# A change to a kernel

A Trainium2 kernel in raw Bass. Each change is traced through the code before it is run; then its result is given, and at the end why.

## The inputs

From the reference program:

~~~python
D_MODEL = 1024
BATCH = 1
SEQ = 256
DEPTH = 1
CHUNK = 64
EPS = 1e-6
D_MIX = D_MODEL
D_A = D_MIX // 2
A_HEADS = 4
A_HEAD_DIM = D_A // A_HEADS
GMLP_BLOCK = 128
D_B = D_MIX - D_A
B_HEADS = 4
B_KEY_DIM = D_B // B_HEADS
B_VAL_DIM = D_B // B_HEADS
D_BK = B_HEADS * B_KEY_DIM
D_BV = B_HEADS * B_VAL_DIM
D_IN = 2 * D_A + 2 * D_BK + 2 * D_BV
N_GROUPS = 4
EXPERTS_PER_GROUP = 8
N_EXPERTS = N_GROUPS * EXPERTS_PER_GROUP
TOP_K_IN_GROUP = 2
D_EXPERT = D_MODEL // 2
MOE_BLOCK = 256
DEPTH_2 = 2
N_MIXERS = 2
N_NSA_LAYERS = (DEPTH_2 + 1) // 2
N_DIFF_LAYERS = DEPTH_2 // 2
HEAD_DIM = 64
ROPE_DIM = HEAD_DIM // 4
ROPE_THETA = 500000.0
NSA_HEADS = D_MODEL // HEAD_DIM
NSA_GROUPS = 4
NSA_HPG = NSA_HEADS // NSA_GROUPS
CMP_BLOCK = 32
CMP_STRIDE = 16
CMP_HIDDEN = 2 * HEAD_DIM
SEL_BLOCK = 64
SEL_TOPK = 16
WINDOW = 512
NSA_Q_CHUNK = 64
NSA_Q_W = NSA_HEADS * HEAD_DIM
NSA_KV_W = NSA_GROUPS * HEAD_DIM
NSA_IN = NSA_Q_W + 6 * NSA_KV_W + 3 * NSA_HEADS
ATT_BLOCK = 128
def setup_inputs(seed=0):
    out = dict(first_inputs(seed))
    for name, value in second_inputs(seed + 1).items():
        if name != "x":
            out[name + "_2"] = value
    return out
def setup_inputs(seed=0):
    import zlib
    import numpy as np
    out = dict(_drawn_inputs(seed))
    spreads = {}
    factors = {'gmlp_v_gain': 2.845,
     'hgrn_lower_bounds': 5.428,
     'b_group_router': 8.0,
     'b_expert_router': 4.302,
     'ln_mix_g_2': 8.0,
     'ln_mlp_g_2': 2.899,
     'b_ada_2': 2.717,
     'nsa_b_gate_2': 8.0,
     'nsa_q_gain_2': 8.0,
     'nsa_k_gain_2': 8.0,
     'nsa_pe_k_2': 8.0,
     'nsa_pe_v_2': 3.435,
     'diff_q_gain_2': 8.0,
     'diff_k_gain_2': 8.0,
     'diff_lk1_2': 3.779,
     'diff_lq2_2': 8.0,
     'diff_lk2_2': 8.0,
     'diff_subln_g_2': 171.012}
    for name, (base, spread) in spreads.items():
        noise = np.random.default_rng([zlib.crc32(name.encode()), seed]).standard_normal(out[name].shape)
        drawn = base * np.exp(spread * noise) if base else spread * noise
        out[name] = __import__('jax').numpy.asarray(drawn.astype(out[name].dtype))
    for name, factor in factors.items():
        out[name] = (out[name] * factor).astype(out[name].dtype)
    return out
~~~

## The kernel

This version passes the check below. Parts that the changes do not touch are left out, as marked.

~~~python
import math
from contextlib import ExitStack
import concourse.bass as bass
# ... lines 4 to 9 stand in the diff
ALU = mybir.AluOpType
ACT = mybir.ActivationFunctionType
AX = mybir.AxisListType.X
P = 128
D = 1024
KC = D // P
S = 256
NT = S // P
NB = 512
SLAB = KC * NB
SLOTS = 6
EPS = 1e-6
NEG = -1e30
HA = 4
CH = 64
NE = 32
# ... lines 26 to 28 left out
BT = 64
PAIRS = NE // 2
# ... lines 31 to 33 left out
DH = 64
QH = 16
GR = 4
RD = 8
# ... lines 38 to 40 left out
DFF = 4096
MC = DFF // NB
TWO_PI = 2.0 * math.pi
PI1 = 6.28125
PI2 = float(round((TWO_PI - PI1) * 2.0 ** 22)) / 2.0 ** 22
PI3 = TWO_PI - PI1 - PI2
ROUND = 1.5 * 2.0 ** 23
LAM0 = 0.8 - 0.6 * math.exp(-0.3)
ROWS = {}
# ... lines 50 to 57 left out
SLABS = {}
# ... lines 59 to 62 left out
    SLABS[_name] = _at
# ... lines 64 to 69 left out
    def __init__(self, eng, sem, it=None, per=0):
        self.eng, self.sem, self.it, self.per, self.n = eng, sem, it, per, 0
    def value(self):
        return self.n if self.it is None else self.it * self.per + self.n
    def sig(self, ins):
        self.n += 1
        ins.then_inc(self.sem, 1)
    def then(self, ins):
        self.sig(ins)
        self.eng.wait_ge(self.sem, self.value())
class Ring:
    def __init__(self):
        self.n, self.last, self.loads = 0, [0] * SLOTS, [0] * SLOTS
    def take(self, slot):
        free = self.last[slot]
        self.n += 1
        self.last[slot] = self.n
        self.loads[slot] += 1
        return free, self.loads[slot]
    def skip(self, slots, rounds):
        for _ in range(rounds):
            for s in slots:
                self.take(s)
def build(nc, d, out):
    with ExitStack() as ctx:
        def sb(name, shape, dt=F32):
# ... lines 96 to 108 stand in the diff
        ones = sb("ones", [P, P])
        cols = sb("cols", [P, NROWS])
        acol = sb("acol", [P, NADA])
        mod = sb("mod", [P, NADA])
        sel4 = sb("sel4", [P, 1])
        gain_a = sb("gain_a", [P, 4, KC])
        epsc = sb("epsc", [P, 1])
        scrap = sb("scrap", [P, 1])
        ss = sb("ss", [P, 64])
        rms = sb("rms", [P, 64])
        rstd = sb("rstd", [P, 64])
        zb = sb("zb", [P, NB], BF16)
        ps = [ctx.enter_context(nc.psum_tensor(f"bank{i}", [P, NB], F32)) for i in range(8)]
        def view(buf, at, *shape):
            n = math.prod(shape)
            flat = buf
            if len(buf.shape) == 3:
                flat = buf[:, :, :].rearrange("p a b -> p (a b)")
            else:
                flat = buf[:, :]
            v = flat[:, at:at + n]
            if len(shape) == 2:
                return v.rearrange("p (a b) -> p a b", b=shape[1])
            if len(shape) == 3:
                return v.rearrange("p (a b c) -> p a b c", b=shape[1], c=shape[2])
            return v
# ... lines 135 to 179 left out
        sqn = view(work, 0, NT, 1536)
# ... lines 181 to 193 left out
        rt = view(work, 11266, 2, NT * RD)
        kk = view(work, 11298, 2, NT * RD)
# ... lines 196 to 200 left out
        cadd = view(work, 11570, NT, 16)
# ... lines 202 to 204 left out
        qg = view(mixT, 560, DH)
        kg = view(mixT, 624, 3, DH)
        gbc = view(xn, 1024, D)
        rep = view(xn, 0, KC, P)
        dmask = cum[:, 2]
        cm01 = sb("cm01", [P, NT, 16])
        posi = sb("posi", [P, NT], I32)
# ... lines 212 to 217 stand in the diff
        dl = view(work, 11602, 8)
        wr = sb("wr", [P, KC, NG + NE])
        router_b = sb("router_b", [P, NG + NE])
        iota = sb("iota", [P, BT])
        iotai = sb("iotai", [P, BT], I32)
        desc = sb("desc", [P, NE])
        before = sb("before", [P, P])
# ... lines 225 to 231 stand in the diff
        slabs_used = sem("slabs_used")
        const_ready = sem("const_ready")
        pool_step = sem("pool_step")
        dve_step = sem("dve_step")
        act_step = sem("act_step")
        dve_const = sem("dve_const")
        sum_ready = sem("sum_ready")
        rms_ready = sem("rms_ready")
# ... lines 240 to 242 left out
        hT_dve = sem("hT_dve")
        hT_act = sem("hT_act")
# ... lines 245 to 247 left out
        half_psum = sem("half_psum")
        proj_act = sem("proj_act")
        proj_dve = sem("proj_dve")
# ... lines 251 to 281 left out
        router_act = sem("router_act")
        chosen_ready = sem("chosen_ready")
# ... lines 284 to 291 stand in the diff
        rope_act = sem("rope_act")
        rep_ready = sem("rep_ready")
# ... lines 294 to 299 left out
        rows_ready = sem("rows_ready")
# ... lines 301 to 320 left out
        pT_act = sem("pT_act")
        pT_dve = sem("pT_dve")
# ... lines 323 to 332 stand in the diff
        class Pairs:
            def __init__(self, tag, used, used0, landed, landed0, block0):
                self.used, self.used0, self.landed, self.landed0 = used, used0, landed, landed0
# ... lines 336 to 349 left out
                self.scattered = sem(tag + "_scattered")
            def wait_used(self, eng, q, k):
# ... lines 352 to 357 stand in the diff
        ESLOT = (2, 3, 4, 5, 0, 1)
        main = Pairs("main", slabs_used, SLABS["experts"], [landed[s] for s in ESLOT],
                     [16 * walk.loads[s] for s in ESLOT], 0)
        ovf = Pairs("ovf", sem("ovf_used"), 0, [sem(f"ovf_landed{k}") for k in range(6)], [0] * 6, NE)
        NU = 2 * NT * GR
        NUD = 4 * NT
# ... lines 364 to 369 stand in the diff
        def bank_done(eng, name, s, t, half):
            if t == 0:
                eng.wait_ge(half_psum, half + 1)
            else:
                eng.wait_ge(slabs_used, (in_slab(s) if name == "w_in" else SLABS[name] + s) + 1)
        def k_slab(w, n0):
            return w.rearrange("(c p) n -> p c n", p=P)[:, :, n0:n0 + NB]
        def slab(slot):
            return ring[:, slot].rearrange("p (c n) -> p c n", n=NB)
        @block.sync
        def _(sp):
            r = Ring()
            def load(slot, src, dst=None):
                free, _ = r.take(slot)
                if free > 0:
                    sp.wait_ge(slabs_used, free)
                sp.dma_start(slab(slot) if dst is None else dst, src).then_inc(landed[slot], 16)
# ... lines 387 to 397 left out
            for first, last in ((1, 3), (3, 5)):
                with sp.Fori(first, last) as i:
                    for k in range(6):
                        sp.wait_ge(slabs_used, i * 6 + (k - 5))
                        if first == 1:
                            src = mixed_slab(i, k)
                        else:
                            src = ada_ls[1, bass.ds(i * 6 + (k - 18), 1)].rearrange("s p c n -> (s p) c n")
                        sp.dma_start(slab(k), src).then_inc(landed[k], 16)
            r.skip(range(6), 5)
# ... lines 408 to 423 stand in the diff
                with sp.Fori(1, 3) as i:
# ... lines 425 to 434 stand in the diff
            PARTS = ((d["w_gate"], 1), (d["w_up"], 1), (d["w_down"], 2))
            for k in range(6):
                src, dst = expert(PARTS[k // 2][0], k % 2, k, PARTS[k // 2][1])
                load(ESLOT[k], src, dst)
            with sp.Fori(1, PAIRS) as q:
                for k in range(6):
                    src, dst = expert(PARTS[k // 2][0], q * 2 + k % 2, k, PARTS[k // 2][1])
                    main.wait_used(sp, q - 1, k + 1)
                    sp.dma_start(dst, src).then_inc(main.landed[k], 16)
            r.skip(ESLOT, PAIRS - 1)
            with sp.If(any_overflow(sp) > 0):
                for q in range(OVF_PAIRS):
                    e = [sp.value_load(oexp_i[0:1, 2 * q + k:2 * q + k + 1], min_val=0, max_val=NE - 1) for k in range(2)]
                    for k in range(6):
                        src, dst = expert(PARTS[k // 2][0], e[k % 2], k, PARTS[k // 2][1])
                        if q == 0:
                            main.wait_used(sp, PAIRS - 1, k + 1)
                        else:
                            ovf.wait_used(sp, q - 1, k + 1)
                        sp.dma_start(dst, src).then_inc(ovf.landed[k], 16)
                ovf.wait_used(sp, OVF_PAIRS - 1, 6)
            for s in range(5):
                load(NSLOT[s], k_slab(d["nsa_w_in_2"], s * NB))
            cmp_w = ring[:, NSLOT[5]].rearrange("p (w j m) -> p w j m", w=2, m=P)
            load(NSLOT[5], d["nsa_w_ck1_2"].rearrange("(j p) m -> p j m", p=P), cmp_w[:, 0])
            sp.dma_start(cmp_w[:, 1], d["nsa_w_cv1_2"].rearrange("(j p) m -> p j m", p=P)).then_inc(cv1_in, 16)
            for s in range(2):
# ... lines 462 to 470 stand in the diff
            sp.wait_ge(done, 16)
        @block.gpsimd
# ... lines 473 to 512 left out
        def _(act):
# ... lines 514 to 643 left out
            def projections(name, half, parts):
                for s in parts:
                    for t in range(NT):
                        src = ps[(s % 2) * 2 + t]
                        bank_done(act, name, s, t, half + s)
                        w, at = parts[s]
                        if w:
                            step.sig(act.activation(sqn[:, t, at:at + w], src[:, 0:w], ACT.Square))
                        act.activation(proj[:, t, s * NB:(s + 1) * NB], src[:, :], ACT.Copy).then_inc(proj_act, 1)
            def unit_exp(u, nk):
                act.wait_ge(nm_ready, u + 1)
                for i in range(4):
# ... lines 656 to 671 stand in the diff
                    src = ps[gp][DH * o:DH * o + DH, 0:S]
                    act.activation(kz[0:DH, 0, 2 * gp + o], src, ACT.Copy).then_inc(kz_act, 1)
                    act.activation(kz[DH:P, 0, 2 * gp + o, 0:S - 1], src[:, 1:S], ACT.Copy).then_inc(kz_act, 1)
            for w in range(2):
                act.wait_ge(cmp_psum, w + 1)
                step.then(act.activation(pc[:, w:w + 1], ps[4 + w][:, 64:65], ACT.Copy))
                act.activation(hc[:, w], ps[4 + w][:, 0:GR * NCMP], ACT.Silu, bias=pc[:, w:w + 1]).then_inc(cmp_act, 1)
            act.wait_ge(cmp_psum, 3)
            act.activation(kcm[0:GR * NCMP], ps[6][0:GR * NCMP, 0:DH], ACT.Square, accum_out=ss[0:GR * NCMP, 48:49]).then_inc(cmp_act, 1)
# ... lines 681 to 695 left out
            for i in range(NU + 4):
# ... lines 697 to 701 left out
                if 0 <= u < NU:
                    n = u // 2
                    if u % 2 == 0:
                        act.wait_ge(pcT_psum, n + 1)
                        act.activation(pcT[0:NCMP, n % 2], ps[7][0:NCMP, :].rearrange("p (h q) -> p h q", h=4), ACT.Copy).then_inc(pcT_ready, 1)
                    act.wait_ge(pT_psum, u + 1)
                    act.activation(pT[u % 2][0], ps[4][:, :].rearrange("p (h q) -> p h q", h=4), ACT.Copy).then_inc(pT_act, 1)
                u = i - 4
                if u >= 0 and u % 2:
                    n = u // 2
                    t, g = n // GR, n % GR
# ... lines 713 to 728 stand in the diff
                        act.dma_start(lamv[:, k], bc(d[name], DH)).then_inc(diff_in_sem, 16)
                    for k, name in enumerate(("diff_q_gain_2", "diff_k_gain_2")):
# ... lines 731 to 753 stand in the diff
                    act.activation(dqT[w][:, 4 * k:4 * k + 4, 0:P], ps[4 * w + k][:, :].rearrange("p (h q) -> p h q", h=4), ACT.Copy).then_inc(heads_act, 1)
            for i in range(NUD + 4):
# ... lines 756 to 760 left out
                if 0 <= u < NUD:
                    nk = (u // 4 + 1) * P
                    act.wait_ge(pT_psum, NU + u + 1)
                    act.activation(pT[u % 2][0][:, 0:2 * (u // 4 + 1)], ps[4 + u % 2][:, 0:2 * nk].rearrange("p (h q) -> p h q", q=P),
                                   ACT.Copy).then_inc(pT_act, 1)
                u = i - 4
                if u >= 0:
                    t = u // 4
                    act.wait_ge(ot_psum, 8 + u + 1)
                    act.activation(proj[:, t, (u % 4) * S:(u % 4) * S + S], ps[6 + u % 2][:, 0:S], ACT.Copy).then_inc(ot_ready, 1)
# ... lines 771 to 777 stand in the diff
                act.activation(mixT[:, c], ps[c // 2][:, (c % 2) * S:(c % 2) * S + S], ACT.Copy, scale=lamv[:, 1, 0:1]).then_inc(mixT_act, 1)
            mlp(1)
        @block.vector
        def _(v):
            step = Steps(v, dve_step)
            def norm(i):
                v.wait_ge(rms_ready, RMS_NORM[i])
                step.then(v.reciprocal(rstd[:, 0:NT], rms[:, 0:NT]))
                for t in range(NT):
                    v.tensor_scalar(xn[:, t], x[:, t], rstd[:, t:t + 1], None, ALU.mult).then_inc(xn_ready, 1)
            def norm_out(i, gain, bias=None):
                for c in range(0, 4):
                    if c % 2 == 0:
                        v.wait_ge(xnT_psum, 4 * i + (1 if c == 0 else 3))
                    src = ps[4 + c // 2][:, (c % 2) * S:(c % 2) * S + S]
# ... lines 793 to 895 left out
            def bcast(ap, n):
                return ap.unsqueeze(2).to_broadcast([P, ap.shape[1], n])
# ... lines 898 to 1032 left out
            for l in range(2):
                for w, (name, part) in enumerate((("mix", 1), ("mlp", 4))):
# ... lines 1035 to 1056 stand in the diff
                norm(i)
                norm_out(j, lambda c: gain_a[:, 2 * l + which, c:c + 1],
                         lambda c: mod[:, (l * 6 + 3 * which) * KC + c:(l * 6 + 3 * which) * KC + c + 1])
# ... lines 1060 to 1064 left out
            def rope(first, heads):
                h = proj[:, :, first:first + heads * DH].rearrange("p t (h e) -> p t h e", e=DH)
                a, b = h[:, :, :, 0:RD], h[:, :, :, RD:2 * RD]
                w = lambda i: rope_s[:, i, 0:NT * heads * RD].rearrange("p (t h i) -> p t h i", t=NT, i=RD)
                over = lambda ap: ap.unsqueeze(2).to_broadcast([P, NT, heads, RD])
                step.sig(v.tensor_tensor(w(0), a, over(cos), ALU.mult))
                step.sig(v.tensor_tensor(w(1), b, over(sin), ALU.mult))
                step.sig(v.tensor_tensor(w(2), b, over(cos), ALU.mult))
# ... lines 1073 to 1078 stand in the diff
                    step.then(v.tensor_tensor(h, h, bcast(rstd[:, r0 + per * t:r0 + per * t + heads], DH), ALU.mult))
                    step.then(v.tensor_tensor(h, h, gain.unsqueeze(1).to_broadcast([P, heads, DH]), ALU.mult))
            def unit_max(u, nk):
# ... lines 1082 to 1087 left out
                v.wait_ge(dve_step, step.n)
                for k in range(2):
                    b = ps[2 * (u % 2) + k][:, :].rearrange("p (h k) -> p h k", h=2)
# ... lines 1091 to 1096 stand in the diff
                    for t in range(NT):
                        if name:
                            bank_done(v, name, s, t, half + s)
                        a = slice(s * NB, s * NB + NB)
                        step.then(v.tensor_tensor(res[:, s, t], ps[banks(s, t)][:, :], gbc[:, a], ALU.mult))
# ... lines 1102 to 1107 stand in the diff
            v.wait_ge(gl_psum, 1)
            v.tensor_tensor(gl, ps[7][:, 0:NT * 3 * QH].rearrange("p (t n) -> p t n", t=NT),
                            bgl.unsqueeze(1).to_broadcast([P, NT, 3 * QH]), ALU.add).then_inc(gl_dve, 1)
            for gp in range(2):
                v.wait_ge(kz_psum, 3 + gp)
                for o in range(2):
                    src = ps[2 + gp][DH * o:DH * o + DH, 0:S]
                    v.tensor_copy(kz[0:DH, 1, 2 * gp + o], src).then_inc(kz_dve, 1)
# ... lines 1116 to 1129 stand in the diff
            v.wait_ge(cmp_psum, 4)
            v.tensor_copy(vcm[0:NCMP], ps[7][0:NCMP, 0:GR * DH].rearrange("p (g e) -> p g e", e=DH)).then_inc(cmp_dve, 1)
            scaled(1536, GR, 16, 24, kg[:, 1])
            v.wait_ge(rope_act, 1)
            rope_s = view(work, 8192, 4, 256)
            v.wait_ge(cmp_psum, 2)
            rope(1536, GR)
            v.sem_inc(rows_ready, 1)
# ... lines 1138 to 1172 left out
            for o in range(2):
                for t in range(NT):
                    gate = gl[:, t].rearrange("p (h w) -> p h w", w=6)[:, :, 3 * o]
                    at = (o * NT + t) * 8
# ... lines 1177 to 1181 left out
            def unit_weights(u, t, g, br):
# ... lines 1183 to 1189 left out
                v.tensor_tensor(E[u % 3][:, :, 0:nk], E[u % 3][:, :, 0:nk], bcast(s4, nk), ALU.mult).then_inc(p_ready, 1)
            for i in range(NU + 2):
# ... lines 1192 to 1194 left out
                if 0 <= u < NU:
                    unit_weights(u, u // 8, (u // 2) % GR, u % 2)
                u = i - 2
# ... lines 1198 to 1207 stand in the diff
            norm2(5, 4, 1, 0)
            gate_cols(2, 1, 2)
            v.wait_ge(diff_in_sem, 6 * 16)
            for k in range(2):
                step.then(v.tensor_tensor(lamv[:, 2 * k], lamv[:, 2 * k], lamv[:, 2 * k + 1], ALU.mult))
            for k in range(2):
# ... lines 1214 to 1240 stand in the diff
            def diff_weights(u, nk):
                v.wait_ge(e_ready, 4 * (u + 1))
# ... lines 1243 to 1247 left out
                v.wait_ge(dve_step, step.n)
# ... lines 1249 to 1256 left out
            v.wait_ge(sq_act, 2)
            for t in range(NT):
# ... lines 1259 to 1265 stand in the diff
                v.tensor_tensor(o, o, bcast(rstd[:, 8 * t:8 * t + 8], P), ALU.mult).then_inc(orow_ready, 1)
# ... lines 1267 to 1272 stand in the diff
        def _(pe):
            r = Ring()
            step = Steps(pe, pe_step)
            def arrived(slot):
                _, loads = r.take(slot)
                pe.wait_ge(landed[slot], 16 * loads)
# ... lines 1279 to 1286 left out
            def product(bank, lhs, t, slot):
                w = slab(slot)
                for c in range(KC):
                    m = pe.matmul(bank[:, :], lhs[:, c, t * P:t * P + P], w[:, c, :], start=(c == 0), stop=(c == KC - 1))
                return m
# ... lines 1292 to 1310 left out
            def ada(first, last):
                for n in range(first, last):
                    slot = ada_slab(n) % SLOTS
# ... lines 1314 to 1625 left out
            def outputs(u, t, g, br):
# ... lines 1627 to 1637 left out
                for kb in range(t + 1):
                    at = 1792 + 512 * br + g * DH
# ... lines 1640 to 1650 left out
            for s in range(2):
                arrived(NSLOT[s])
                for t in range(NT):
                    product(ps[2 * s + t], mixT, t, NSLOT[s]).then_inc(slabs_used if t else half_psum, 1)
            def mlp(l):
                norm2(4 + 2 * l, 3 + 2 * l)
# ... lines 1657 to 1713 stand in the diff
            pe.wait_ge(proj_act, 26)
            pe.wait_ge(gate_ready, 6)
            for w in range(2):
                pe.wait_ge(rows_ready, 5 + w)
# ... lines 1718 to 1754 left out
            for c in range(KC):
                for t in range(NT):
                    ins = pe.transpose(ps[c // 2][:, (c % 2) * S + t * P:(c % 2) * S + t * P + P], proj[:, t, c * P:c * P + P], ident[:, :])
                if c % 2:
                    ins.then_inc(abT_psum, 1)
# ... lines 1760 to 1768 stand in the diff
        "w_gate", "w_up", "w_down", "final_gain", "c_2", "positions_2", "ln_mix_g_2", "ln_mlp_g_2", "w_ada_2",
        "b_ada_2", "w_mlp_in_2", "w_mlp_out_2", "nsa_w_in_2", "nsa_b_gate_2", "nsa_q_gain_2", "nsa_k_gain_2",
# ... lines 1771 to 1791 left out
~~~

## The check

Each version is built for the chip and then run in the instruction-level simulator with its race detector on. The run must end, and the outputs must be finite and agree with the reference within bounds. A version can fail by a data race, a semaphore race, a deadlock, NaN or inf, wrong values, a read of memory that it has not written, or a refusal by the build. The simulator fills memory that was never written with NaN and refuses most reads of bytes that still belong to an earlier tile.

## Change 1, to the kernel above

~~~diff
--- before.py
+++ after.py
@@ -4,6 +4,7 @@
 import numpy as np
 from concourse import mybir
 F32 = mybir.dt.float32
+F32R = mybir.dt.float32r
 BF16 = mybir.dt.bfloat16
 I32 = mybir.dt.int32
 U32 = mybir.dt.uint32
@@ -96,13 +97,17 @@
             return ctx.enter_context(nc.sbuf_tensor(name, shape, dt))
         def sem(name):
             return ctx.enter_context(nc.semaphore(name))
-        ring = sb("ring", [P, SLOTS, SLAB])
+        def sb_twice(name, shape):
+            at = -(-nc.sbuf_base // 32) * 32
+            buf = sb(name, shape)
+            return buf, nc.alloc_sbuf_tensor_at(name + "_r", shape, F32R, offset=at)
+        ring, ring_r = sb_twice("ring", [P, SLOTS, SLAB])
         x = sb("x", [P, NT, D])
         xn = sb("xn", [P, NT, D])
-        hT = sb("hT", [P, KC, S])
+        hT, hT_r = sb_twice("hT", [P, KC, S])
         proj = sb("proj", [P, NT, 6 * NB])
-        mixT = sb("mixT", [P, KC, S])
-        work = sb("work", [P, 11776])
+        mixT, mixT_r = sb_twice("mixT", [P, KC, S])
+        work, work_r = sb_twice("work", [P, 11776])
         ident = sb("ident", [P, P])
         cum = sb("cum", [P, 3, P])
         same = sb("same", [P, 2])
@@ -212,6 +217,10 @@
         cossin = sb("cossin", [P, 2, NT * RD])
         inv = sb("inv", [P, RD])
         hid = [view(work, 1024 * i, 4, S) for i in range(2)]
+        hid_lo = [view(work_r, 1024 * i, 4, S) for i in range(2)]
+        hid_hi = [view(work, 2048 + 1024 * i, 4, S) for i in range(2)]
+        hid_hi_r = [view(work_r, 2048 + 1024 * i, 4, S) for i in range(2)]
+        h_hi, h_hi_r = mixT, mixT_r
         dqT = [qcT, view(work, 6144, 8, S)]
         dsq = view(work, 8192, NT, 1536)
         lamv = view(work, 11346, 4, DH)
@@ -225,7 +234,7 @@
         posb = sb("posb", [P, BLOCKS + 2, NT])
         cwb = sb("cwb", [P, BLOCKS + 2, NT])
         oexp_i = sb("oexp_i", [P, OVF + 1], I32)
-        RMS_NORM = [1, 4, 5, 6, 9, 10, 13]
+        RMS_NORM = [1, 4, 5, 6, 10, 11, 15]
         x_in = sem("x_in")
         small_in = [sem(f"small_in{i}") for i in range(4)]
         landed = [sem(f"landed{i}") for i in range(SLOTS)]
@@ -284,8 +293,10 @@
         pos_psum = sem("pos_psum")
         blocks_ready = sem("blocks_ready")
         overflow_ready = sem("overflow_ready")
-        MSLOT = (4, 5, 0, 1)
         NSLOT = (2, 3, 4, 5, 0, 1)
+        DSLOT = (4, 5, 0, 1, 2, 3)
+        MSLOT = ((4, 5, 0, 1), (0, 1, 2, 3))
+        HSLOT = ((2, 3), (4, 5))
         cv1_in = sem("cv1_in")
         nsa_in_sem = sem("nsa_small_in")
         rope_dve = sem("rope_dve")
@@ -323,10 +334,16 @@
         ot_psum = sem("ot_psum")
         ot_ready = sem("ot_ready")
         hid_ready = sem("hid_ready")
+        hid_hi_ready = sem("hid_hi_ready")
+        sq_ready = sem("sq_ready")
+        hi_ready = sem("hi_ready")
+        lo_ready = sem("lo_ready")
+        h_hi_ready = sem("h_hi_ready")
+        h_lo_ready = sem("h_lo_ready")
         relu_ready = sem("relu_ready")
         diff_in_sem = sem("diff_small_in")
         res = view(work, 4096, 2, NT, NB)
-        dgain = view(mixT, 0, 2, DH)
+        dgain = view(work, 11610, 2, DH)
         lam_dve = sem("lam_dve")
         lam_act = sem("lam_act")
         orow_ready = sem("orow_ready")
@@ -352,6 +369,23 @@
                 eng.wait_ge(self.used, q * 6 + (self.used0 + k))
             def wait_landed(self, eng, q, k):
                 eng.wait_ge(self.landed[k], q * 16 + (self.landed0[k] + 16))
+        def ring_at(l):
+            w = Ring()
+            w.skip(range(SLOTS), 5)
+            w.skip(range(2), 1)
+            w.skip(ESLOT, PAIRS)
+            w.skip(NSLOT, 1)
+            w.skip(NSLOT[0:2], 1)
+            if l:
+                w.skip(MSLOT[0], 4)
+                w.skip(DSLOT, 1)
+                w.skip(DSLOT[0:2], 1)
+            return w.loads
+        def wait_mlp_slab(eng, l, i, n):
+            slot = MSLOT[l][n % 4]
+            eng.wait_ge(landed[slot], i * 16 + 16 * (ring_at(l)[slot] + 1 + n // 4))
+        def wait_mlp_used(eng, l, i, n):
+            eng.wait_ge(slabs_used, i * 4 + (SLABS[f"mlp{l}"] + n + 1))
         walk = Ring()
         walk.skip(range(SLOTS), 5)
         walk.skip(range(2), 1)
@@ -364,6 +398,8 @@
         OBANK = (5, 0)
         MIXBANK = (4, 5, 2, 3)
         block = ctx.enter_context(nc.Block())
+        def heads(buf, per, first, n):
+            return buf[:, 0:NT * per].rearrange("p (t h) -> p t h", t=NT)[:, :, first:first + n]
         def any_overflow(eng):
             eng.wait_ge(overflow_ready, 1)
             return eng.value_load(oexp_i[0:1, OVF:OVF + 1], min_val=0, max_val=OVF)
@@ -408,16 +444,17 @@
             for s in range(2):
                 load(s, k_slab(d["w_out"], s * NB))
             def mlp_load(l):
+                slots = MSLOT[l]
                 win = d["w_mlp_in_2"][l].rearrange("(c p) (j n) -> j p c n", p=P, n=NB)
                 wout = d["w_mlp_out_2"][l].rearrange("(j c p) n -> j p c n", p=P, c=NB // P)
                 def one(n, j, second):
                     w = wout if second else win
-                    dst = ring[:, MSLOT[n % 4]].rearrange("p (c n) -> p c n", n=D if second else NB)
+                    dst = ring[:, slots[n % 4]].rearrange("p (c n) -> p c n", n=D if second else NB)
                     return dst, w[bass.ds(j, 1)].rearrange("j p c n -> (j p) c n")
                 def fixed(n):
                     k, second = ((n + 1) // 2, n % 2 == 0) if 0 < n < 15 else (0 if n == 0 else 8, n == 15)
                     dst, src = one(n, k - 1 if second else k, second)
-                    load(MSLOT[n % 4], src, dst)
+                    load(slots[n % 4], src, dst)
                 for n in range(4):
                     fixed(n)
                 n0 = r.n - 4
@@ -425,10 +462,12 @@
                     for m in range(4):
                         dst, src = one(m, i * 2 + (-1, 1, 0, 2)[m], m % 2 == 0)
                         sp.wait_ge(slabs_used, i * 4 + (n0 + m - 3))
-                        sp.dma_start(dst, src).then_inc(landed[MSLOT[m]], 16)
-                r.skip(MSLOT, 2)
+                        sp.dma_start(dst, src).then_inc(landed[slots[m]], 16)
+                r.skip(slots, 2)
                 for n in range(12, 16):
                     fixed(n)
+                for k in range(2):
+                    r.last[HSLOT[l][k]] = r.n - 1 + k
             def expert(w, e, k, halves):
                 return (w[bass.ds(e, 1)].rearrange("e (c p) n -> (e p) c n", p=P),
                         ring[:, ESLOT[k]].rearrange("p (c n) -> p c n", n=halves * NB))
@@ -462,9 +501,9 @@
                 load(NSLOT[s], k_slab(d["nsa_w_out_2"], s * NB))
             mlp_load(0)
             for s in range(6):
-                load(NSLOT[s], k_slab(d["diff_w_in_2"], s * NB))
+                load(DSLOT[s], k_slab(d["diff_w_in_2"], s * NB))
             for s in range(2):
-                load(NSLOT[s], k_slab(d["diff_w_out_2"], s * NB))
+                load(DSLOT[s], k_slab(d["diff_w_out_2"], s * NB))
             mlp_load(1)
             sp.wait_ge(x_ready, 28)
             sp.dma_start(out.rearrange("(t p) n -> p t n", p=P), x[:, :, :]).then_inc(done, 16)
@@ -656,16 +695,21 @@
                     src = ps[2 * (u % 2) + i // 2][:, (i % 2) * S:(i % 2) * S + nk]
                     act.activation(E[u % 3][:, i, 0:nk], src, ACT.Exp, bias=nm[:, u % 2, i:i + 1], scale=SCALE,
                                    accum_out=sums[:, u % 2, i:i + 1]).then_inc(e_ready, 1)
-            act.wait_ge(rope_dve, 1)
-            act.activation(cossin[:, :, :], rt, ACT.Sin).then_inc(rope_act, 1)
+            def head_roots(k, per, first, n):
+                act.wait_ge(sum_ready, k)
+                act.activation(heads(rms, per, first, n), heads(ss, per, first, n), ACT.Sqrt, bias=epsc[:, 0:1],
+                               scale=1.0 / DH).then_inc(rms_ready, 1)
             norm2(3, 2, 0, 0)
             projections("nsa_in", 8, {0: (512, 0)})
             gate_rows(0, 4)
-            projections("nsa_in", 8, {1: (512, 512), 3: (256, 1024), 4: (256, 1280)})
+            projections("nsa_in", 8, {1: (512, 512)})
+            head_roots(3, 24, 0, QH)
+            act.wait_ge(rope_dve, 1)
+            act.activation(cossin[:, :, :], rt, ACT.Sin).then_inc(rope_act, 1)
+            projections("nsa_in", 8, {3: (256, 1024), 4: (256, 1280)})
             act.wait_ge(gl_dve, 1)
             act.activation(gl, gl, ACT.Sigmoid).then_inc(gl_ready, 1)
-            act.wait_ge(sum_ready, 3)
-            act.activation(rms[:, 0:48], ss[:, 0:48], ACT.Sqrt, bias=epsc[:, 0:1], scale=1.0 / DH).then_inc(rms_ready, 1)
+            head_roots(4, 24, QH, 2 * GR)
             for gp in range(2):
                 act.wait_ge(kz_psum, gp + 1)
                 for o in range(2):
@@ -713,16 +757,29 @@
                     act.wait_ge(ot_psum, n + 1)
                     act.activation(mixT[:, 2 * g:2 * g + 2, t * P:t * P + P], ps[6][:, 0:S].rearrange("p (j q) -> p j q", j=2),
                                    ACT.Copy).then_inc(ot_ready, 1)
+            def high(l, i, n):
+                src = MSLOT[l][n % 4]
+                wait_mlp_slab(act, l, i, n)
+                if isinstance(i, int) and i * 4 + n < 2:
+                    act.wait_ge(slabs_used, SLABS[f"mlp{l}"] - 1 + n)
+                else:
+                    wait_mlp_used(act, l, i, n - 2)
+                act.activation(ring_r[:, HSLOT[l][n % 2]], ring[:, src], ACT.Copy).then_inc(hi_ready, 1)
             def mlp(l):
+                high(l, 0, 0)
                 norm2(4 + 2 * l, 3 + 2 * l, l, 1)
+                act.wait_ge(hT_act, 4 * (4 + 2 * l))
+                act.activation(h_hi_r[:, 4:KC], hT[:, 4:KC], ACT.Copy).then_inc(h_hi_ready, 1)
+                high(l, 0, 1)
                 def relu2(k, par, first=0):
                     for n in range(2):
                         act.wait_ge(slabs_used, k * 2 + (SLABS[f"mlp{l}"] + first))
                         o = hid[par][:, 2 * n:2 * n + 2]
                         act.activation(o, ps[4 + n][:, :].rearrange("p (m q) -> p m q", m=2), ACT.Relu).then_inc(relu_ready, 1)
                         act.wait_ge(relu_ready, k * 2 + (l * 2 * MC + n + 1))
-                        act.activation(o, o, ACT.Square).then_inc(hid_ready, 1)
+                        act.activation(o, o, ACT.Square).then_inc(sq_ready, 1)
                 relu2(0, 0, 1)
+                high(l, 0, 2)
                 gate_rows(1 + 2 * l, 6)
                 if l == 0:
                     for k, name in enumerate(("diff_lq1_2", "diff_lk1_2", "diff_lq2_2", "diff_lk2_2")):
@@ -731,23 +788,28 @@
                         act.dma_start(dgain[:, k], bc(d[name], DH)).then_inc(diff_in_sem, 16)
                 with act.Fori(0, 3) as i:
                     relu2(i * 2 + 1, 1)
+                    high(l, i, 3)
+                    high(l, i, 4)
                     relu2(i * 2 + 2, 0)
+                    high(l, i, 5)
+                    high(l, i, 6)
                 relu2(7, 1)
+                high(l, 3, 3)
             mlp(0)
             norm2(5, 4, 1, 0)
             projections("diff_in", 15, {0: (512, 0)})
             gate_rows(2, 4)
+            act.wait_ge(lam_dve, 1)
+            act.activation(lamv[:, 0, 0:2], lamv[:, 0, 0:2], ACT.Exp).then_inc(lam_act, 1)
             projections("diff_in", 15, {1: (512, 512)})
+            head_roots(5, 32, 0, QH)
             for s in (2, 3):
                 for t in range(NT):
                     src = ps[(s % 2) * 2 + t]
                     bank_done(act, "diff_in", s, t, 15 + s)
                     step.sig(act.activation(dsq[:, t, (s - 2) * NB:(s - 1) * NB], src[:, :], ACT.Square))
                     act.activation(proj[:, t, s * NB:(s + 1) * NB], src[:, :], ACT.Copy).then_inc(proj_act, 1)
-            act.wait_ge(lam_dve, 1)
-            act.activation(lamv[:, 0, 0:2], lamv[:, 0, 0:2], ACT.Exp).then_inc(lam_act, 1)
-            act.wait_ge(sum_ready, 4)
-            act.activation(rms[:, 0:64], ss[:, 0:64], ACT.Sqrt, bias=epsc[:, 0:1], scale=1.0 / DH).then_inc(rms_ready, 1)
+            head_roots(6, 32, QH, QH)
             for w in range(2):
                 act.wait_ge(heads_psum, 7 + 2 * w)
                 for k in range(2):
@@ -771,7 +833,7 @@
             act.wait_ge(ot_ready, 16)
             for t in range(NT):
                 act.activation(work[:, t * D:(t + 1) * D], proj[:, t, 0:D], ACT.Square).then_inc(sq_act, 1)
-            act.wait_ge(sum_ready, 5)
+            act.wait_ge(sum_ready, 7)
             act.activation(rms[:, 0:16], ss[:, 0:16], ACT.Sqrt, bias=epsc[:, 0:1], scale=1.0 / P).then_inc(rms_ready, 1)
             act.wait_ge(abT_psum, 8)
             for c in range(4, KC):
@@ -1035,22 +1097,6 @@
                     sc = mod[:, (l * 6 + part) * KC:(l * 6 + part + 1) * KC]
                     g = cols[:, ROWS[name] + l * KC:ROWS[name] + (l + 1) * KC]
                     step.sig(v.scalar_tensor_tensor(gain_a[:, 2 * l + w], sc, 1.0, g, ALU.add, ALU.mult))
-            step.sig(v.tensor_scalar(dmask, before[:, :], NEG, None, ALU.mult))
-            step.sig(v.tensor_scalar(cadd, cm01[:, :, :], -1.0, -NEG, ALU.add, ALU.mult))
-            v.wait_ge(nsa_in_sem, 9 * 16)
-            step.then(v.tensor_copy(kk[:, 0, 0:NT], posi[:, :]))
-            step.then(v.tensor_tensor(rt[:, 1].rearrange("p (t i) -> p t i", t=NT), bcast(kk[:, 0, 0:NT], RD),
-                                      inv[:, :].unsqueeze(1).to_broadcast([P, NT, RD]), ALU.mult))
-            step.then(v.tensor_scalar(kk[:, 0], rt[:, 1], 1.0 / TWO_PI, 0.25, ALU.mult, ALU.add))
-            step.then(v.tensor_scalar(kk[:, 1], rt[:, 1], 1.0 / TWO_PI, None, ALU.mult))
-            step.then(v.tensor_scalar(kk, kk, ROUND, None, ALU.add))
-            step.then(v.tensor_scalar(kk, kk, ROUND, None, ALU.subtract))
-            step.then(v.tensor_copy(rt[:, 0], rt[:, 1]))
-            for part in (PI1, PI2, PI3):
-                step.then(v.scalar_tensor_tensor(rt, kk, -part, rt, ALU.mult, ALU.add))
-            step.then(v.tensor_scalar(rt[:, 0], rt[:, 0], math.pi / 2, None, ALU.add))
-            step.then(v.tensor_scalar(rt, rt, 3.1415925, -3.1415925, ALU.min, ALU.max))
-            v.sem_inc(rope_dve, 1)
             cos = cossin[:, 0].rearrange("p (t i) -> p t i", t=NT)
             sin = cossin[:, 1].rearrange("p (t i) -> p t i", t=NT)
             def norm2(i, j, l, which):
@@ -1073,6 +1119,11 @@
                 step.then(v.tensor_tensor(w(3), a, over(sin), ALU.mult))
                 step.sig(v.tensor_tensor(a, w(0), w(1), ALU.subtract))
                 step.then(v.tensor_tensor(b, w(2), w(3), ALU.add))
+            def query_sums(per, sq3):
+                for t in range(NT):
+                    step.sig(v.tensor_reduce(ss[:, per * t:per * t + QH], sq3[:, t, 0:QH * DH].rearrange("p (h e) -> p h e", e=DH), AX, ALU.add))
+                v.wait_ge(dve_step, step.n)
+                v.sem_inc(sum_ready, 1)
             def scaled(first, heads, r0, per, gain):
                 for t in range(NT):
                     h = proj[:, t, first:first + heads * DH].rearrange("p (h e) -> p h e", e=DH)
@@ -1091,6 +1142,10 @@
                     step.sig(v.tensor_reduce(nm[:, u % 2, 2 * k:2 * k + 2], b[:, :, 0:nk], AX, ALU.max))
                 v.wait_ge(dve_step, step.n)
                 v.tensor_scalar(nm[:, u % 2], nm[:, u % 2], -SCALE, None, ALU.mult).then_inc(nm_ready, 1)
+            def low(l, i, n):
+                slot = MSLOT[l][n % 4]
+                v.wait_ge(hi_ready, i * 4 + (16 * l + n + 1))
+                v.tensor_tensor(ring_r[:, slot], ring[:, slot], ring[:, HSLOT[l][n % 2]], ALU.subtract).then_inc(lo_ready, 1)
             def residual(name, half, gate, banks):
                 v.wait_ge(gate_ready, 2 * gate + 2)
                 for s in range(2):
@@ -1102,6 +1157,28 @@
                         v.tensor_tensor(x[:, t, a], x[:, t, a], res[:, s, t], ALU.add).then_inc(x_ready, 1)
             norm2(3, 2, 0, 0)
             gate_cols(0, 0, 2)
+            step.sig(v.tensor_scalar(dmask, before[:, :], NEG, None, ALU.mult))
+            step.sig(v.tensor_scalar(cadd, cm01[:, :, :], -1.0, -NEG, ALU.add, ALU.mult))
+            v.wait_ge(nsa_in_sem, 9 * 16)
+            step.then(v.tensor_copy(kk[:, 0, 0:NT], posi[:, :]))
+            step.then(v.tensor_tensor(rt[:, 1].rearrange("p (t i) -> p t i", t=NT), bcast(kk[:, 0, 0:NT], RD),
+                                      inv[:, :].unsqueeze(1).to_broadcast([P, NT, RD]), ALU.mult))
+            step.then(v.tensor_scalar(kk[:, 0], rt[:, 1], 1.0 / TWO_PI, 0.25, ALU.mult, ALU.add))
+            step.then(v.tensor_scalar(kk[:, 1], rt[:, 1], 1.0 / TWO_PI, None, ALU.mult))
+            step.then(v.tensor_scalar(kk, kk, ROUND, None, ALU.add))
+            step.then(v.tensor_scalar(kk, kk, ROUND, None, ALU.subtract))
+            step.then(v.tensor_copy(rt[:, 0], rt[:, 1]))
+            for part in (PI1, PI2, PI3):
+                step.then(v.scalar_tensor_tensor(rt, kk, -part, rt, ALU.mult, ALU.add))
+            step.then(v.tensor_scalar(rt[:, 0], rt[:, 0], math.pi / 2, None, ALU.add))
+            step.then(v.tensor_scalar(rt, rt, 3.1415925, -3.1415925, ALU.min, ALU.max))
+            v.sem_inc(rope_dve, 1)
+            v.wait_ge(proj_act, 10 + 4)
+            query_sums(24, sqn)
+            v.wait_ge(rms_ready, 7)
+            step.then(v.reciprocal(heads(rstd, 24, 0, QH), heads(rms, 24, 0, QH)))
+            scaled(0, QH, 0, 24, qg)
+            v.sem_inc(rows_ready, 1)
             for t in range(NT):
                 bank_done(v, "nsa_in", 2, t, 10)
                 v.tensor_copy(proj[:, t, 2 * NB:3 * NB], ps[t][:, :]).then_inc(proj_dve, 1)
@@ -1116,14 +1193,12 @@
                     v.tensor_copy(kz[DH:P, 1, 2 * gp + o, 0:S - 1], src[:, 1:S]).then_inc(kz_dve, 1)
             v.wait_ge(proj_act, 10 + 8)
             for t in range(NT):
-                step.sig(v.tensor_reduce(ss[:, 24 * t:24 * t + 24], sqn[:, t].rearrange("p (h e) -> p h e", e=DH), AX, ALU.add))
+                step.sig(v.tensor_reduce(ss[:, 24 * t + QH:24 * t + 24], sqn[:, t, QH * DH:].rearrange("p (h e) -> p h e", e=DH), AX, ALU.add))
             v.wait_ge(dve_step, step.n)
             v.sem_inc(sum_ready, 1)
-            v.wait_ge(rms_ready, 7)
-            step.then(v.reciprocal(rstd[:, 0:48], rms[:, 0:48]))
-            scaled(0, QH, 0, 24, qg)
-            v.sem_inc(rows_ready, 1)
             v.wait_ge(rms_ready, 8)
+            step.then(v.reciprocal(heads(rstd, 24, QH, 2 * GR), heads(rms, 24, QH, 2 * GR)))
+            v.wait_ge(rms_ready, 9)
             G15 = GR * NCMP
             step.then(v.reciprocal(rstd[0:G15, 48:49], rms[0:G15, 48:49]))
             v.scalar_tensor_tensor(kcm[0:G15], ps[6][0:G15, 0:DH], rstd[0:G15, 48:49], kg[0:G15, 0], ALU.mult, ALU.mult).then_inc(cmp_dve, 1)
@@ -1198,10 +1273,35 @@
                 if u >= 8:
                     v.wait_ge(pT_psum, u + 1)
                     v.tensor_copy(pT[u % 2][1], ps[5][:, :].rearrange("p (h q) -> p h q", h=4)).then_inc(pT_dve, 1)
+            low(0, 0, 0)
             residual("nsa_out", 13, 0, lambda s, t: 2 * s + t)
             def mlp(l):
                 norm2(4 + 2 * l, 3 + 2 * l, l, 1)
+                v.wait_ge(hT_dve, 4 * (4 + 2 * l))
+                step.then(v.tensor_copy(h_hi_r[:, 0:4], hT[:, 0:4]))
+                v.tensor_tensor(hT_r[:, 0:4], hT[:, 0:4], h_hi[:, 0:4], ALU.subtract).then_inc(h_lo_ready, 1)
+                v.wait_ge(h_hi_ready, l + 1)
+                v.tensor_tensor(hT_r[:, 4:KC], hT[:, 4:KC], h_hi[:, 4:KC], ALU.subtract).then_inc(h_lo_ready, 1)
                 gate_cols(1 + 2 * l, l, 5)
+                low(l, 0, 1)
+                def hidden_parts(k, par):
+                    for n in range(2):
+                        v.wait_ge(sq_ready, k * 2 + (l * 2 * MC + n + 1))
+                        a = slice(2 * n, 2 * n + 2)
+                        v.tensor_copy(hid_hi_r[par][:, a], hid[par][:, a]).then_inc(hid_hi_ready, 1)
+                        v.wait_ge(hid_hi_ready, k * 2 + (l * 2 * MC + n + 1))
+                        v.tensor_tensor(hid_lo[par][:, a], hid[par][:, a], hid_hi[par][:, a], ALU.subtract).then_inc(hid_ready, 1)
+                hidden_parts(0, 0)
+                low(l, 0, 2)
+                with v.Fori(0, 3) as i:
+                    hidden_parts(i * 2 + 1, 1)
+                    low(l, i, 3)
+                    low(l, i, 4)
+                    hidden_parts(i * 2 + 2, 0)
+                    low(l, i, 5)
+                    low(l, i, 6)
+                hidden_parts(7, 1)
+                low(l, 3, 3)
                 v.wait_ge(slabs_used, SLABS[f"mlp{l}"] + 16)
                 residual(None, 0, 1 + 2 * l, lambda s, t: 2 * t + s)
             mlp(0)
@@ -1214,27 +1314,31 @@
                 step.then(v.tensor_reduce(dl[:, k:k + 1], lamv[:, 2 * k], AX, ALU.add))
             step.then(v.tensor_copy(lamv[:, 0, 0:2], dl[:, 0:2]))
             v.sem_inc(lam_dve, 1)
-            for s in (4, 5):
-                for t in range(NT):
-                    bank_done(v, "diff_in", s, t, 15 + s)
-                    v.tensor_copy(proj[:, t, s * NB:(s + 1) * NB], ps[(s % 2) * 2 + t][:, :]).then_inc(proj_dve, 1)
             v.wait_ge(lam_act, 1)
             step.then(v.tensor_tensor(dl[:, 0:1], lamv[:, 0, 1:2], lamv[:, 0, 0:1], ALU.subtract))
             step.sig(v.tensor_scalar(dl[:, 0:1], dl[:, 0:1], -LAM0, None, ALU.add))
             step.then(v.tensor_scalar(lamv[:, 1, 0:1], cols[:, ROWS["subln"]:ROWS["subln"] + 1], 1.0 - LAM0, None, ALU.mult))
+            rope_s = view(work, 0, 4, 256)
+            def rows_of(w):
+                v.wait_ge(rms_ready, 12 + w)
+                step.then(v.reciprocal(heads(rstd, 32, QH * w, QH), heads(rms, 32, QH * w, QH)))
+                scaled(1024 * w, QH, 16 * w, 32, dgain[:, w])
+                rope(1024 * w, QH)
+                v.sem_inc(rows_ready, 1)
+            v.wait_ge(proj_act, 18 + 4)
+            query_sums(32, sqn)
+            rows_of(0)
             v.wait_ge(proj_act, 18 + 8)
             for t in range(NT):
-                step.sig(v.tensor_reduce(ss[:, 32 * t:32 * t + 16], sqn[:, t, 0:1024].rearrange("p (h e) -> p h e", e=DH), AX, ALU.add))
                 step.sig(v.tensor_reduce(ss[:, 32 * t + 16:32 * t + 32], dsq[:, t, 0:1024].rearrange("p (h e) -> p h e", e=DH), AX, ALU.add))
             v.wait_ge(dve_step, step.n)
             v.sem_inc(sum_ready, 1)
-            v.wait_ge(rms_ready, 11)
-            step.then(v.reciprocal(rstd[:, 0:64], rms[:, 0:64]))
-            rope_s = view(work, 0, 4, 256)
+            rows_of(1)
+            for s in (4, 5):
+                for t in range(NT):
+                    bank_done(v, "diff_in", s, t, 15 + s)
+                    v.tensor_copy(proj[:, t, s * NB:(s + 1) * NB], ps[(s % 2) * 2 + t][:, :]).then_inc(proj_dve, 1)
             for w in range(2):
-                scaled(1024 * w, QH, 16 * w, 32, dgain[:, w])
-                rope(1024 * w, QH)
-                v.sem_inc(rows_ready, 1)
                 v.wait_ge(heads_psum, 8 + 2 * w)
                 for k in range(2):
                     v.tensor_copy(dqT[w][:, 4 * k:4 * k + 4, P:S], ps[4 * w + 2 + k][:, :].rearrange("p (h q) -> p h q", h=4)).then_inc(heads_dve, 1)
@@ -1259,7 +1363,7 @@
                 step.sig(v.tensor_reduce(ss[:, 8 * t:8 * t + 8], work[:, t * D:(t + 1) * D].rearrange("p (h e) -> p h e", e=P), AX, ALU.add))
             v.wait_ge(dve_step, step.n)
             v.sem_inc(sum_ready, 1)
-            v.wait_ge(rms_ready, 12)
+            v.wait_ge(rms_ready, 14)
             step.then(v.reciprocal(rstd[:, 0:16], rms[:, 0:16]))
             for t in range(NT):
                 o = proj[:, t, 0:D].rearrange("p (h e) -> p h e", e=P)
@@ -1267,6 +1371,7 @@
             v.wait_ge(abT_psum, 6)
             for c in range(0, 4):
                 v.tensor_scalar(mixT[:, c], ps[c // 2][:, (c % 2) * S:(c % 2) * S + S], lamv[:, 1, 0:1], None, ALU.mult).then_inc(mixT_dve, 1)
+            low(1, 0, 0)
             residual("diff_out", 21, 2, lambda s, t: 4 + 2 * s + t)
             mlp(1)
         @block.tensor
@@ -1657,57 +1762,54 @@
                 pe.wait_ge(x_ready, 16 + 8 * l)
                 for i in range(4):
                     pe.matmul(ps[i][:, :], zb[:, 0:P], zb[:, :], start=True, stop=True, skip_group_check=True)
-                base = [16 * r.loads[s] for s in MSLOT]
-                def hidden(k, slot):
+                def in_parts(out, hi, lo, rhs_hi, rhs_lo, start, stop):
+                    pe.matmul(out, hi, rhs_hi, start=start, stop=False, skip_group_check=True)
+                    pe.matmul(out, hi, rhs_lo, start=False, stop=False, skip_group_check=True)
+                    return pe.matmul(out, lo, rhs_hi, start=False, stop=stop, skip_group_check=True)
+                def parts_of(n, wide):
+                    return [ring_r[:, slot].rearrange("p (c n) -> p c n", n=wide) for slot in (HSLOT[l][n % 2], MSLOT[l][n % 4])]
+                def hidden(k, i, n):
+                    pe.wait_ge(lo_ready, i * 4 + (16 * l + n + 1))
                     if not isinstance(k, int) or k + l > 0:
-                        pe.wait_ge(hid_ready, k * 2 + l * 2 * MC)
-                    w = slab(slot)
+                        pe.wait_ge(relu_ready, k * 2 + l * 2 * MC)
+                    hi, lo = parts_of(n, NB)
                     for m in range(4):
                         for c in range(KC):
-                            ins = pe.matmul(ps[4 + m // 2][:, (m % 2) * S:(m % 2) * S + S], w[:, c, m * P:m * P + P], hT[:, c],
-                                            start=(c == 0), stop=(c == KC - 1))
+                            ins = in_parts(ps[4 + m // 2][:, (m % 2) * S:(m % 2) * S + S], hi[:, c, m * P:m * P + P],
+                                           lo[:, c, m * P:m * P + P], h_hi_r[:, c], hT_r[:, c], c == 0, c == KC - 1)
                     ins.then_inc(slabs_used, 1)
-                def output(k, par, slot):
+                def output(k, par, i, n):
                     pe.wait_ge(hid_ready, k * 2 + (l * 2 * MC + 2))
-                    w = ring[:, slot].rearrange("p (c n) -> p c n", n=D)
+                    pe.wait_ge(lo_ready, i * 4 + (16 * l + n + 1))
+                    hi, lo = parts_of(n, D)
                     for t in range(NT):
-                        for n in range(2):
+                        for b in range(2):
+                            a = slice(b * NB, b * NB + NB)
                             for c in range(4):
-                                ins = pe.matmul(ps[2 * t + n][:, :], hid[par][:, c, t * P:t * P + P], w[:, c, n * NB:n * NB + NB],
-                                                start=False, stop=(c == 3), skip_group_check=True)
+                                ins = in_parts(ps[2 * t + b][:, :], hid_hi_r[par][:, c, t * P:t * P + P], hid_lo[par][:, c, t * P:t * P + P],
+                                               hi[:, c, a], lo[:, c, a], False, c == 3)
                     ins.then_inc(slabs_used, 1)
-                def wait_slab(i, n):
-                    q, m = n // 4, n % 4
-                    pe.wait_ge(landed[MSLOT[m]], i * 16 + (base[m] + 16 + 16 * q))
-                zero = 0
-                wait_slab(zero, 0)
-                hidden(zero, MSLOT[0])
+                pe.wait_ge(h_lo_ready, 2 * l + 2)
+                hidden(0, 0, 0)
                 gate_rows(1 + 2 * l, 6)
                 with pe.Fori(0, 3) as i:
-                    wait_slab(i, 1)
-                    hidden(i * 2 + 1, MSLOT[1])
-                    wait_slab(i, 2)
-                    output(i * 2, 0, MSLOT[2])
-                    wait_slab(i, 3)
-                    hidden(i * 2 + 2, MSLOT[3])
-                    wait_slab(i, 4)
-                    output(i * 2 + 1, 1, MSLOT[0])
-                wait_slab(3, 1)
-                hidden(7, MSLOT[1])
-                wait_slab(3, 2)
-                output(6, 0, MSLOT[2])
-                wait_slab(3, 3)
-                output(7, 1, MSLOT[3])
-                r.skip(MSLOT, 4)
+                    hidden(i * 2 + 1, i, 1)
+                    output(i * 2, 0, i, 2)
+                    hidden(i * 2 + 2, i, 3)
+                    output(i * 2 + 1, 1, i, 4)
+                hidden(7, 3, 1)
+                output(6, 0, 3, 2)
+                output(7, 1, 3, 3)
+                r.skip(MSLOT[l], 4)
             mlp(0)
             norm2(5, 4)
             pe.wait_ge(x_ready, 20)
             for s in range(6):
-                arrived(NSLOT[s])
+                arrived(DSLOT[s])
                 for t in range(NT):
                     if s >= 2:
                         pe.wait_ge(proj_act, 18 + 2 * (s - 2) + t + 1)
-                    product(ps[(s % 2) * 2 + t], hT, t, NSLOT[s]).then_inc(slabs_used if t else half_psum, 1)
+                    product(ps[(s % 2) * 2 + t], hT, t, DSLOT[s]).then_inc(slabs_used if t else half_psum, 1)
                 if s == 0:
                     gate_rows(2, 4)
             pe.wait_ge(proj_dve, 4 + 4)
@@ -1760,9 +1862,9 @@
             pe.wait_ge(mixT_dve, 8)
             pe.wait_ge(mixT_act, 8)
             for s in range(2):
-                arrived(NSLOT[s])
-                for t in range(NT):
-                    product(ps[4 + 2 * s + t], mixT, t, NSLOT[s]).then_inc(slabs_used if t else half_psum, 1)
+                arrived(DSLOT[s])
+                for t in range(NT):
+                    product(ps[4 + 2 * s + t], mixT, t, DSLOT[s]).then_inc(slabs_used if t else half_psum, 1)
             mlp(1)
 _INS = ["x", "norm1_gain", "w_in", "gmlp_v_gain", "gmlp_w_s", "gmlp_b_s", "hgrn_lower_bounds", "hgrn_out_gain",
         "w_out", "norm2_gain", "w_group_router", "b_group_router", "w_expert_router", "b_expert_router",
~~~

### Trace

1. Hunks in order.
- `F32R`; `sb_twice` adds float32r tensors `ring_r`, `hT_r`, `mixT_r`, `work_r` at the offsets of `ring`, `hT`, `mixT`, `work`.
- Views `hid_lo` (work_r 0..2048), `hid_hi`/`hid_hi_r` (2048..4096), `h_hi` = `mixT`.
- `RMS_NORM` tail becomes 10, 11, 15.
- `DSLOT`, `MSLOT` per layer, `HSLOT`; six new semaphores; `dgain` moves to work 11610.
- `ring_at`, `wait_mlp_slab`, `wait_mlp_used`, `heads`.
- SP: per-layer slots, `r.last[HSLOT]`, diff slabs on `DSLOT`.
- ACT: `head_roots` splits each Sqrt; Sin and Exp move; `high`; Square signals `sq_ready`.
- DVE: rope table block moves later; `query_sums`, `low`, `hidden_parts`, `rows_of`; slab 4, 5 copies move later.
- PE: three float32r matmuls per product; `DSLOT`.

2. Do the counters agree? `sum_ready`: NSA queries 3, keys 4, diff 5 and 6, sub-norm 7; ACT waits for 3, 4, 5, 6, 7. `rms_ready`: norm 6, queries 7, keys 8, compressed key 9, norms 10 and 11, diff 12 and 13, sub-norm 14, last norm 15. DVE waits for 7, 8, 9, `12 + w`, 14, and `RMS_NORM` matches. Each value has one producer in sequence.

3. Does the NSA reorder form a cycle? ACT's `head_roots(3, ...)` follows slab 1, so `proj_act` reaches 14 without it. DVE has already raised `rope_dve` and then waits for `proj_act` 14. The slab 2 copies come after `scaled`, which needs only `rms_ready` 7. No cycle appears. `heads(ss, 24, 0, 16)` is columns 0..15 and 24..39, which `query_sums(24, sqn)` writes. The wait `nsa_in_sem, 9 * 16` moves with its block and precedes the read of `qg`. The first `rows_ready` now comes earlier; the PE lines that consume it are left out.

4. Diff reorder. `rope_s` (work 0..1024) overlaps `sqn[:, 0, 0:1024]`. `query_sums` ends with `v.wait_ge(dve_step, step.n)` before `rows_of(0)`, and ACT's later squares go to `dsq` at 8192. PE waits for `proj_dve, 4 + 4` before the head transposes, and those copies precede DVE's `heads_psum` wait. `dgain` spans 11610..11738, after `dl` (11602..11610) and below 11776; the other views of `work` are partly left out.

5. Ring slots. Number the MLP slabs g = 4i + n, 0..15, and let B = `SLABS["mlp0"]`. `HSLOT[0]` = (2, 3) = `NSLOT[0:2]`, the `nsa_w_out_2` slabs. `high` for g = 0 waits for `slabs_used` B − 1 and g = 1 for B, the completions of those two slabs. `HSLOT[1]` = (4, 5) = `DSLOT[0:2]` likewise. From g = 2 the wait is B + g − 1, the PE use of g − 2, which itself waited on `lo_ready`, so DVE's read of the high slot is covered. `r.last` gives slot 2 the count of g = 14 and slot 3 that of g = 15, which protects the diff loads. `ring_at` repeats SP's take sequence, and `n // 4` adds the wrap for n = 4, 5, 6.

6. MLP pipeline by hand, l = 0. PE order: g0 hidden 0, g1 hidden 1, g2 output 0, g3 hidden 2, g4 output 1, up to g13 hidden 7, g14 output 6, g15 output 7. ACT: `relu2(0)` at B + 1, high 2 at B + 1, `relu2(1)` and high 3 at B + 2, high 4 at B + 3. Count B + 3 needs `hid_ready` 2 and `lo_ready` 3, which DVE gives in `hidden_parts(0, 0)` and `low(l, 0, 2)`, ahead of the loop. Trip i = 1: `relu2(3)` at B + 6, highs 7 and 8, `relu2(4)` at B + 8. End: `relu2(7)` at B + 14, high 15 at B + 14. `hi_ready` and `lo_ready` total 16 a layer, as `16 * l` assumes. All waits can be met.

7. Reuse of `hid[par]` and banks 4, 5. `relu2(k)` overwrites bytes read by output k − 2, complete at B + 2k − 1, and waits for B + 2k. `hidden(k)` waits for `relu_ready` 2k, the Relu reads of both banks; the Square touches only SBUF. In each bank the second `start=True` group begins after the first group's last matmul, so only finished bits are cleared. Banks 0..3 are opened by the `zb` matmuls.

8. Early `low(0, 0, 0)` before `residual("nsa_out", ...)`: it needs `hi_ready` 1, hence the slab 0 product, which the printed lines do not tie to the residual. The `mixT_r` writes follow `norm2`, so they come after PE's reads of `mixT`. Same-engine reads in DVE are guarded by `step.then` and `hid_hi_ready`.

9. Numerics: hi·hi + hi·lo + lo·hi drops only lo·lo, small against each product. All new writes to the float32r tensors are 4-byte elements into SBUF from ACT or DVE. What the builder demands of float32r producers, or how it treats `alloc_sbuf_tensor_at` over a live tensor, the Trainium skill does not say.

10. Who writes each read under its own name? PE reads `ring_r` high and low slots, `h_hi_r`, `hT_r`, `hid_hi_r`, `hid_lo`; each has a writer under the same name. DVE differs. `high` does `act.activation(ring_r[:, HSLOT[l][n % 2]], ring[:, src], ACT.Copy)`, and `low` then does `v.tensor_tensor(ring_r[:, slot], ring[:, slot], ring[:, HSLOT[l][n % 2]], ALU.subtract)`. For g = 0 the second input is `ring[:, 2]`, 16 KiB a partition. Its last write under `ring` was the DMA of `nsa_w_out_2` slab 0; the bytes were since written under `ring_r`, a separately allocated tensor. No line writes slot 2 under `ring` in between. The read through `ring` therefore meets bytes that belong to another tensor, which is the case the simulator refuses.

11. The same shape recurs later: `h_hi[:, 0:4]` (`mixT`) is read after `tensor_copy(h_hi_r[:, 0:4], ...)`, and `hid_hi[par]` (`work`) after the write to `hid_hi_r[par]`. Both follow `low(0, 0, 0)` in DVE's order.

12. Weighing. Steps 2 to 8 show no race, semaphore fault or cycle in the printed lines. Step 10 occurs on every schedule, at the first `low`, before any float32r matmul. A refusal by the build over the aliases or float32r is possible but has no printed line behind it. If the simulator treats two tensors over one address as shared owners, the values are right and the version passes. The forecast is a refused read of `ring[:, 2]` in `low(0, 0, 0)`, on bytes last written as `ring_r`.

Verdict before the run: it reads memory that it has not written, or goes out of bounds (chance of passing: 30 in 100).

### Result

The version read memory that it had not written, or went out of bounds.

~~~text
RuntimeError: Attempt to read data for sbuf tensor ring (id: 6) accessed memory that's potentially conflicting with
  - ring_r_49 (line 103, 
~~~

## Trying a fix

Steps 10 and 11 found this: `ring (id: 6)` is the tensor read, and `ring_r_49`, made at line 103 in `sb_twice`, is the conflicting one; the message is cut after `line 103,`. The repair must read each high part under the name that wrote it, in `low`, the `h_hi` subtractions and `hidden_parts`.

~~~diff
--- before.py
+++ after.py
@@ -219,7 +219,6 @@
         hid = [view(work, 1024 * i, 4, S) for i in range(2)]
         hid_lo = [view(work_r, 1024 * i, 4, S) for i in range(2)]
-        hid_hi = [view(work, 2048 + 1024 * i, 4, S) for i in range(2)]
         hid_hi_r = [view(work_r, 2048 + 1024 * i, 4, S) for i in range(2)]
-        h_hi, h_hi_r = mixT, mixT_r
+        h_hi_r = mixT_r
         dqT = [qcT, view(work, 6144, 8, S)]
         dsq = view(work, 8192, NT, 1536)
@@ -1146,5 +1145,5 @@
                 slot = MSLOT[l][n % 4]
                 v.wait_ge(hi_ready, i * 4 + (16 * l + n + 1))
-                v.tensor_tensor(ring_r[:, slot], ring[:, slot], ring[:, HSLOT[l][n % 2]], ALU.subtract).then_inc(lo_ready, 1)
+                v.tensor_tensor(ring_r[:, slot], ring[:, slot], ring_r[:, HSLOT[l][n % 2]], ALU.subtract).then_inc(lo_ready, 1)
             def residual(name, half, gate, banks):
                 v.wait_ge(gate_ready, 2 * gate + 2)
@@ -1280,7 +1279,7 @@
                 v.wait_ge(hT_dve, 4 * (4 + 2 * l))
                 step.then(v.tensor_copy(h_hi_r[:, 0:4], hT[:, 0:4]))
-                v.tensor_tensor(hT_r[:, 0:4], hT[:, 0:4], h_hi[:, 0:4], ALU.subtract).then_inc(h_lo_ready, 1)
+                v.tensor_tensor(hT_r[:, 0:4], hT[:, 0:4], h_hi_r[:, 0:4], ALU.subtract).then_inc(h_lo_ready, 1)
                 v.wait_ge(h_hi_ready, l + 1)
-                v.tensor_tensor(hT_r[:, 4:KC], hT[:, 4:KC], h_hi[:, 4:KC], ALU.subtract).then_inc(h_lo_ready, 1)
+                v.tensor_tensor(hT_r[:, 4:KC], hT[:, 4:KC], h_hi_r[:, 4:KC], ALU.subtract).then_inc(h_lo_ready, 1)
                 gate_cols(1 + 2 * l, l, 5)
                 low(l, 0, 1)
@@ -1291,5 +1290,5 @@
                         v.tensor_copy(hid_hi_r[par][:, a], hid[par][:, a]).then_inc(hid_hi_ready, 1)
                         v.wait_ge(hid_hi_ready, k * 2 + (l * 2 * MC + n + 1))
-                        v.tensor_tensor(hid_lo[par][:, a], hid[par][:, a], hid_hi[par][:, a], ALU.subtract).then_inc(hid_ready, 1)
+                        v.tensor_tensor(hid_lo[par][:, a], hid[par][:, a], hid_hi_r[par][:, a], ALU.subtract).then_inc(hid_ready, 1)
                 hidden_parts(0, 0)
                 low(l, 0, 2)
~~~

All four subtractions now read their high part under the name of its last writer. The first operands were last written as `ring`, `hT` and `work`, and PE already reads the split parts as float32r. Counts, addresses and order are unchanged. The new risk is a VectorE input of float32r beside a float32 one; a race in later code that the stop hid is also possible. Neither has a printed line against it. Chance of passing: 72 in 100.

The patched version passed the check.

The run confirms that reading the high parts as `ring_r`, `h_hi_r` and `hid_hi_r` passes; the patched version was not run on a chip. It adds no wait and moves no address: the same bytes are read in the same order, so it quiets the ownership check rather than mending an ordering. It gives up nothing of the change. The `h_hi_r` and `hid_hi_r` edits were not tested alone.

## Why change 1 failed

The rule comes from the message and the check: for most reads, bytes last written under one tensor may not be read under another tensor at that address. In the kernel before the change each of these buffers was one tensor, whatever views were taken of it, so no such conflict could arise.

The read was already ordered by `hi_ready` and fetched the bytes just written, so by the code only the checker objects.

The trace in hindsight. Step 10 decided it. The reads of step 11 are renamed in the patched version as well; that they would have been refused is not run. The runs settle the open points of steps 9 and 12: the build accepts the aliases and the float32r operands, VectorE inputs included, and the simulator does not share ownership between two tensors over one address. Steps 2, 3, 4, 5, 6 and 8 rested partly on left-out lines (early `rms_ready` counts, PE's `rows_ready` waits, other views of `work`, `SLABS`, the waits before the slab 0 product); the patched version keeps those lines and passes.

To carry over. When a change allocates a second tensor over existing bytes, as `sb_twice` does for float32r, check for every read under which tensor those bytes were last written; a view counts as its tensor. The simulator refuses most reads under the other tensor even when a semaphore orders them.
